# Gate weight low halves in the fast up-projection steps: split moved from a VectorE subtraction to a ScalarE negation plus an accumulating DMA

A Trainium2 kernel in raw Bass, reviewed for correctness before it was run.

## The reference

~~~python
import jax, jax.numpy as jnp
from jax import lax
import numpy as np
D_MODEL = 1024
BATCH = 1
SEQ = 512
DEPTH = 2
N_MIXERS = 2
N_A_LAYERS = (DEPTH + 1) // 2
N_B_LAYERS = DEPTH // 2
CONV_KERNEL = 31
POOL_WINDOWS = (2, 4, 8, 16)
N_POOL_GROUPS = len(POOL_WINDOWS)
POOL_GROUP_DIM = D_MODEL // N_POOL_GROUPS
D_FF = ((8 * D_MODEL // 3 + 127) // 128) * 128
FFN_CONV_KERNEL = 3
RMS_EPS = 1e-6
LN_EPS = 1e-5
kernel_name = "hybrid_conformerconv_msnpool_convffn"
def rmsnorm(x, g):
    xf = x.astype(jnp.float32)
    y = xf * lax.rsqrt(jnp.mean(xf * xf, axis=-1, keepdims=True) + RMS_EPS)
    return (y * g.astype(jnp.float32)).astype(x.dtype)
def layernorm(x, g, b):
    xf = x.astype(jnp.float32)
    mu = jnp.mean(xf, axis=-1, keepdims=True)
    var = jnp.mean(jnp.square(xf - mu), axis=-1, keepdims=True)
    y = (xf - mu) * lax.rsqrt(var + LN_EPS)
    return (y * g.astype(jnp.float32) + b.astype(jnp.float32)).astype(x.dtype)
def causal_dwconv(x, w, b):
    k, c = w.shape
    y = lax.conv_general_dilated(
        x, w[:, None, :].astype(x.dtype),
        window_strides=(1,), padding=((k - 1, 0),),
        dimension_numbers=("NWC", "WIO", "NWC"),
        feature_group_count=c)
    return y + b
def conformer_conv_module(h, w_pw1, b_pw1, w_dw, b_dw, ln_g, ln_b, w_pw2, b_pw2):
    d = h.shape[-1]
    a = jnp.einsum("bsd,de->bse", h, w_pw1) + b_pw1
    u = a[..., :d] * jax.nn.sigmoid(a[..., d:])
    u = causal_dwconv(u, w_dw, b_dw)
    u = jax.nn.silu(layernorm(u, ln_g, ln_b))
    return jnp.einsum("bsd,de->bse", u, w_pw2) + b_pw2
def multiscale_pool_mixer(h, w_grp, b_grp, scale):
    bsz, s, d = h.shape
    hf = h.astype(jnp.float32)
    cs = jnp.concatenate(
        [jnp.zeros((bsz, 1, d), jnp.float32), lax.cumsum(hf, axis=1)], axis=1)
    t = jnp.arange(s)
    outs = []
    for g, w in enumerate(POOL_WINDOWS):
        sl = slice(g * POOL_GROUP_DIM, (g + 1) * POOL_GROUP_DIM)
        c = cs[..., sl]
        lagged = jnp.pad(c[:, : s + 1 - w], ((0, 0), (w - 1, 0), (0, 0)))
        win_sum = c[:, 1:] - lagged
        cnt = jnp.minimum(t + 1, w).astype(jnp.float32)[None, :, None]
        outs.append(win_sum / cnt - hf[..., sl])
    pooled = jnp.stack(outs, axis=2).astype(h.dtype)
    mixed = jnp.einsum("bsgc,gce->bsge", pooled, w_grp).reshape(bsz, s, d)
    return scale * (mixed + b_grp)
def conv_ffn(h, w_up, w_dw, b_dw, w_down):
    up = jnp.einsum("bsd,df->bsf", h, w_up)
    act, gate = up[..., :D_FF], up[..., D_FF:]
    act = causal_dwconv(act, w_dw, b_dw)
    return jnp.einsum("bsf,fd->bsd", jax.nn.silu(act) * gate, w_down)
def setup_inputs(seed: int = 0) -> dict:
    key = jax.random.key(seed)
    ks = jax.random.split(key, 24)
    f32 = jnp.float32
    D, G, Cg = D_MODEL, N_POOL_GROUPS, POOL_GROUP_DIM
    nrm = lambda k, shape, sc: jax.random.normal(k, shape, f32) * sc
    gain = lambda k, shape: 1.0 + 0.05 * jax.random.normal(k, shape, f32)
    return {
        "x": jax.random.normal(ks[0], (BATCH, SEQ, D), f32),
        "norm_mix": gain(ks[1], (DEPTH, D)),
        "norm_ffn": gain(ks[2], (DEPTH, D)),
        "conv_w_pw1": nrm(ks[3], (N_A_LAYERS, D, 2 * D), D ** -0.5),
        "conv_b_pw1": nrm(ks[4], (N_A_LAYERS, 2 * D), 0.02),
        "conv_w_dw": nrm(ks[5], (N_A_LAYERS, CONV_KERNEL, D), CONV_KERNEL ** -0.5),
        "conv_b_dw": nrm(ks[6], (N_A_LAYERS, D), 0.02),
        "conv_ln_g": gain(ks[7], (N_A_LAYERS, D)),
        "conv_ln_b": nrm(ks[8], (N_A_LAYERS, D), 0.02),
        "conv_w_pw2": nrm(ks[9], (N_A_LAYERS, D, D), D ** -0.5),
        "conv_b_pw2": nrm(ks[10], (N_A_LAYERS, D), 0.02),
        "pool_w": nrm(ks[11], (N_B_LAYERS, G, Cg, Cg), Cg ** -0.5),
        "pool_b": nrm(ks[12], (N_B_LAYERS, D), 0.02),
        "pool_scale": gain(ks[13], (N_B_LAYERS, D)),
        "ffn_w_up": nrm(ks[14], (DEPTH, D, 2 * D_FF), D ** -0.5),
        "ffn_w_dw": nrm(ks[15], (DEPTH, FFN_CONV_KERNEL, D_FF), FFN_CONV_KERNEL ** -0.5),
        "ffn_b_dw": nrm(ks[16], (DEPTH, D_FF), 0.02),
        "ffn_w_down": nrm(ks[17], (DEPTH, D_FF, D), D_FF ** -0.5),
        "final_norm": gain(ks[18], (D,)),
    }
def reference(x, norm_mix, norm_ffn, conv_w_pw1, conv_b_pw1, conv_w_dw, conv_b_dw,
              conv_ln_g, conv_ln_b, conv_w_pw2, conv_b_pw2, pool_w, pool_b, pool_scale,
              ffn_w_up, ffn_w_dw, ffn_b_dw, ffn_w_down, final_norm):
    ia, ib = 0, 0
    for i in range(DEPTH):
        h = rmsnorm(x, norm_mix[i])
        if i % N_MIXERS == 0:
            x = x + conformer_conv_module(
                h, conv_w_pw1[ia], conv_b_pw1[ia], conv_w_dw[ia], conv_b_dw[ia],
                conv_ln_g[ia], conv_ln_b[ia], conv_w_pw2[ia], conv_b_pw2[ia])
            ia += 1
        else:
            x = x + multiscale_pool_mixer(h, pool_w[ib], pool_b[ib], pool_scale[ib])
            ib += 1
        h = rmsnorm(x, norm_ffn[i])
        x = x + conv_ffn(h, ffn_w_up[i], ffn_w_dw[i], ffn_b_dw[i], ffn_w_down[i])
    return rmsnorm(x, final_norm)
_drawn_inputs = setup_inputs
def setup_inputs(seed=0):
    import zlib
    import numpy as np
    out = dict(_drawn_inputs(seed))
    spreads = {}
    factors = {'conv_b_pw1': 4.253,
     'conv_ln_b': 5.035,
     'conv_b_pw2': 3.193,
     'pool_b': 4.289,
     'ffn_b_dw': 4.644}
    for name, (base, spread) in spreads.items():
        noise = np.random.default_rng([zlib.crc32(name.encode()), seed]).standard_normal(out[name].shape)
        drawn = base * np.exp(spread * noise) if base else spread * noise
        out[name] = __import__('jax').numpy.asarray(drawn.astype(out[name].dtype))
    for name, factor in factors.items():
        out[name] = (out[name] * factor).astype(out[name].dtype)
    return out
~~~

## The kernel before

This version passed the check below.

Parts that the change does not touch are left out, as marked.

~~~python
import concourse.bass as bass
from concourse import mybir
from contextlib import ExitStack
P = 128
D = 1024
T = 512
FF = 2816
KD = D // P
KF = FF // P
UNIT = 8 * 2 * P
PART = UNIT // 4
PARTS = 4
DOWN_K = KF // 2
DOWN_UNIT = DOWN_K * P
POOL_UNIT = 2 * 2 * 2 * P
TAPS = 31
PAD = TAPS - 1
WINDOWS = (2, 4, 8, 16)
GROUP = D // len(WINDOWS)
BLOCKS = T // P
HT = T // 2
BAND = 3 * P
START = 16
BAND_COLS = len(WINDOWS) * (BAND + START)
RMS_EPS = 1e-6
LN_EPS = 1e-5
DEPTH = 2
PW1_STEPS = 4
PW2_STEPS = 2
UP_STEPS = KF // 2
DOWN_STEPS = KD
PLAIN = 4
FAST = UP_STEPS - PLAIN
UNIT_HALF = UNIT // 2
KH = KD // 2
EARLY = 6
LATE = KF - EARLY
LATE_GROUPS = {6: 4, 10: 8, 14: 12, 18: 14, 20: 16}
ORDER = (1, 5, 6, 3, 7, 2, 4)
PRODUCTS = len(ORDER)
PLACE = {product: n for n, product in enumerate(ORDER)}
RING = 4
TURNS = ((1, None), (5, None), (None, 0), (6, None), (None, 1), (3, None), (None, 2), (7, None), (None, 3),
         (2, None), (None, 4), (4, None), (None, 5), (None, 6), (None, 7))
MIXED = {5: 0, 6: 1, 7: 2, 4: 3}
M_PW1 = 0
M_PW2 = M_PW1 + PW1_STEPS
M_UP = [M_PW2 + PW2_STEPS, 0]
M_DOWN = [M_UP[0] + PLAIN, 0]
M_POOL = M_DOWN[0] + DOWN_STEPS
# ... lines 51 to 57 left out
COL = {}
# ... lines 59 to 64 left out
N_COLS = _at
N_FIRST = COL["w_dw"]
CONV_TILES, SUM_PAIRS = (2, 3, 6, 7), (0, 2)
QUADS = 4
QUAD = P // QUADS
PHASES, PARTS_OF_TAPS = 2, 2
HALF_TAPS = (TAPS + 1) // 2
OFFSETS = HALF_TAPS + PHASES - 1
ENTRIES = (OFFSETS + PHASES - 1) * PARTS_OF_TAPS
SPAN = (PAD + T + 2) // PHASES
TP = T // PHASES
LAG = HALF_TAPS // PHASES
BANK_SUM = 4
BANK_IDLE = 3
NEAR_TILES = (0, 1, 2)
NEAR_SCALE = KD / len(NEAR_TILES)
BANK_MEAN, BANK_DEV, BANK_DEV_SQ, BANK_DELTA, BANK_WARM, BANK_HALF = 3, 2, 3, 6, 5, 7
STAGED = 2
PIECES = (QUADS - STAGED) * PHASES * PARTS_OF_TAPS
CENTRED_AT = 20
SIDE_TAPS = 3
SUM_STEPS = 2 * TAPS + 1 - SIDE_TAPS
BANK_LOW, BANK_EDGE, BANKS_GATE = 4, 5, ((6, 7), (2, 3))
BANKS_LAST = [(1, 4, 5), (2, 6, 7)]
BANKS_ACC = (4, 5)
BANKS_PW1 = [(0, 2), (6, 0), (2, 6), (6, 0)]
BANKS_CONV = ((0, 1, 2, 3), (2, 3, 6, 7), (0, 1, 2, 3), (6, 7, 0, 1))
BANKS_MAP = [(2, 3), (5, 6), (7, 0), (2, 3)]
BANKS_WINDOW = (4, 1, 5, 6, 7, 4, 5, 6)
def build(nc, x_in, vecs, ident_in, band_in, w_pw1, w_pw2, w_up, w_down, w_pool, out):
    f32, f32r = mybir.dt.float32, mybir.dt.float32r
    ALU, ACT = mybir.AluOpType, mybir.ActivationFunctionType
    MUL, ADD, SUB = ALU.mult, ALU.add, ALU.subtract
    ctx = ExitStack()
    with ctx:
# ... lines 100 to 123 left out
        U_HI = at[0]
        u_hi = place("u_hi", [P, EARLY, T], f32r)
        U_LO = at[0]
        u_lo = place("u_lo", [P, KF, T], f32r)
        u_sum = place("u_sum", [P, KF, T], f32, U_LO)
        SIDE_AT = at[0]
        late_hi = place("late_hi", [P, LATE, T], f32r)
        H_HI = at[0]
        h_hi = place("h_hi", [P, KD, T], f32r)
        H_LO = at[0]
        h_lo = place("h_lo", [P, KD, T], f32r)
        W_RAW = at[0]
        w_raw = [place(f"w_raw{s}", [P, UNIT], f32) for s in range(2)]
        RING_AT = at[0]
# ... lines 138 to 147 left out
        ACT_IN = at[0]
        act_in = place("act_in", [P, 2, 2 + T], f32)
        Y_AT = at[0]
# ... lines 151 to 199 left out
        bank = [ctx.enter_context(nc.psum_tensor(f"bank{b}", [P, T], f32)) for b in range(8)]
        def sem(name):
            return ctx.enter_context(nc.semaphore(name))
# ... lines 203 to 230 left out
        dev_summed, squares_summed, delta_mm, var_step, centred = sem("dev_summed"), sem("squares_summed"), sem("delta_mm"), sem("var_step"), sem("centred")
        mean_squared, delta_copied = sem("mean_squared"), sem("delta_copied")
        normed, swished, v_rounded, v_split = sem("normed"), sem("swished"), sem("v_rounded"), sem("v_split")
        tap2_done, tap1_done, conv3_done = sems("tap2_done"), sems("tap1_done"), sems("conv3_done")
        silu_done, act_scaled = sems("silu_done"), sems("act_scaled")
        u_rounded, u_split = sems("u_rounded"), sems("u_split")
        near_loaded, far_loaded = sems("near_loaded"), sems("far_loaded")
        sum1, sum2, sum3, sum4 = sem("sum1"), sem("sum2"), sem("sum3"), sem("sum4")
        op_rounded, op_split, product_done = sem("op_rounded"), sem("op_split"), sem("product_done")
        gate_rounded, gate_split, gate_done = sem("gate_rounded"), sem("gate_split"), sem("gate_done")
        first_copied, second_copied, fifth_copied, low_copied = sem("first_copied"), sem("second_copied"), sem("fifth_copied"), sem("low_copied")
        corner_added, edge_added, gate_used = sem("corner_added"), sem("edge_added"), sems("gate_used")
        late_rounded, late_split = sem("late_rounded"), sem("late_split")
        h_scaled, mixed_added, mixed_rounded, mixed_split = sem("h_scaled"), sem("mixed_added"), sem("mixed_rounded"), sem("mixed_split")
        as_is_rounded, as_is_split = sem("as_is_rounded"), sem("as_is_split")
        band_loaded, band_rounded, first_rounded, pool_vecs = sem("band_loaded"), sem("band_rounded"), sem("first_rounded"), sem("pool_vecs")
        shifted = sem("shifted")
        map_mm, map_rounded, map_split = sem("map_mm"), sem("map_rounded"), sem("map_split")
        window_mm, start_scaled, start_added = sem("window_mm"), sem("start_scaled"), sem("start_added")
# ... lines 250 to 256 left out
        def chunk(tensor, c):
            return flat(tensor[:, bass.ds(c, 1), :])
        def as_f32(ap):
            return ap.bitcast(f32)
        def by_phase(ap):
# ... lines 262 to 264 left out
        def gather(queue, n, q):
            for p in range(PHASES):
                for h in range(PARTS_OF_TAPS):
                    queue.dma_start(gathered[n][quad(q), h, PHASES - 1 - p, :], stage[n][quad(PARTS_OF_TAPS * p + h), q, LAG * h:LAG * h + TP]).then_inc(part_gathered[n], 16)
        def raw_block(half, tile):
            return w_raw[0][:, half * UNIT_HALF:(half + 1) * UNIT_HALF].rearrange("p (k t c) -> p k t c", k=KH, t=2)[:, :, tile, :]
        def step_of(layer, i):
            return FAST * layer + i - PLAIN
        def job(layer, i, n):
# ... lines 274 to 288 left out
        def _(sp):
# ... lines 290 to 304 left out
            def load_step(source, first, m, columns):
                for s in range(2):
                    sp.wait_ge(w_split[s], m)
                    sp.dma_start(w_raw[s][:, 0:columns], source[first + s]).then_inc(raw_loaded[s], 16)
            sp.dma_start(w_raw[1][:, :], w_pw1[0]).then_inc(raw_loaded[1], 16)
            sp.dma_start(par[:, N_FIRST:N_COLS], vecs[:, N_FIRST:N_COLS]).then_inc(taps_loaded, 16)
            sp.dma_start(ident[:, :], ident_in).then_inc(ident_loaded, 16)
            with sp.Fori(1, PW1_STEPS) as i:
                for s in range(2):
                    sp.wait_ge(w_split[s], M_PW1 + i)
                    sp.dma_start(w_raw[s][:, :], w_pw1[2 * i + 1 - s]).then_inc(raw_loaded[s], 16)
            load_step(w_pw2, 0, M_PW2, UNIT)
            for n in range(len(CONV_TILES)):
# ... lines 318 to 321 left out
            for layer in range(DEPTH):
                if layer == 1:
                    for t in range(2):
                        sp.wait_ge(gate_used[t], FAST)
                    sp.dma_start(band_raw[:, :], band_in).then_inc(band_loaded, 16)
                    load_step(w_pool, 0, M_POOL, POOL_UNIT)
                for i in range(PLAIN):
                    load_step(w_up, 2 * i + 2 * UP_STEPS * layer, M_UP[layer] + i, UNIT)
                for i in range(PLAIN, UP_STEPS):
                    before, source = step_of(layer, i), 2 * (i + UP_STEPS * layer)
                    for u in range(2):
                        if i == PLAIN:
                            sp.wait_ge(w_split[u], M_UP[layer] + PLAIN)
                        elif u == 0:
                            sp.wait_ge(sum3, before)
                            sp.wait_ge(op_split, job(layer, i - 1, PLACE[1]) + 1)
                        else:
                            sp.wait_ge(gate_split, 2 * before - 1)
                        sp.dma_start(w_raw[u][:, 0:UNIT_HALF], w_up[source + u][:, 0:UNIT_HALF]).then_inc(near_loaded[u], 16)
                    for u in range(2):
                        if i > PLAIN and u == 0:
                            sp.wait_ge(op_split, job(layer, i - 1, PLACE[4]) + 1)
                        elif i > PLAIN:
                            sp.wait_ge(gate_split, 2 * before)
                        sp.dma_start(w_raw[u][:, UNIT_HALF:UNIT], w_up[source + u][:, UNIT_HALF:UNIT]).then_inc(far_loaded[u], 16)
                sp.wait_ge(sum3, FAST * (layer + 1))
                sp.wait_ge(op_split, FAST * (layer + 1) * PRODUCTS)
                sp.dma_start(w_raw[0][:, 0:DOWN_UNIT], w_down[2 * DOWN_STEPS * layer]).then_inc(raw_loaded[0], 16)
                sp.wait_ge(gate_split, 2 * FAST * (layer + 1))
                sp.dma_start(w_raw[1][:, 0:DOWN_UNIT], w_down[1 + 2 * DOWN_STEPS * layer]).then_inc(raw_loaded[1], 16)
                with sp.Fori(1, DOWN_STEPS) as e:
                    load_step(w_down, 2 * e + 2 * DOWN_STEPS * layer, M_DOWN[layer] + e, DOWN_UNIT)
            for h in range(2):
                for c in range(0, KD, 1 + h):
                    sp.wait_ge(out_ready, KD // 2 * h + c // 2 + 1)
                    sp.dma_start(out[:, c, h * HT:(h + 1) * HT], out_sb[:, c, h * HT:(h + 1) * HT]).then_inc(out_stored, 16)
            sp.wait_ge(out_stored, 16 * 2 * KD)
        @block.gpsimd
        def _(pool):
            def split_late(layer, c):
                pool.wait_ge(late_rounded, LATE * layer + c + 1)
                nc.gpsimd.tensor_tensor(u_lo[:, EARLY + c, :], u_sum[:, EARLY + c, :], as_f32(late_hi[:, c, :]), SUB).then_inc(late_split, 1)
            nc.gpsimd.memset(ones[:, :], 1.0).then_inc(consts_set, 1)
            nc.gpsimd.memset(mean_w[:, :], NEAR_SCALE / D).then_inc(consts_set, 1)
            nc.gpsimd.memset(eps[:, 0:1], RMS_EPS).then_inc(consts_set, 1)
            nc.gpsimd.memset(eps[:, 1:2], LN_EPS).then_inc(consts_set, 1)
            nc.gpsimd.memset(act_in[:, :, 0:2], 0.0).then_inc(consts_set, 1)
            nc.gpsimd.memset(glu[:, :, 0:PAD], 0.0).then_inc(consts_set, 1)
            nc.gpsimd.memset(glu_even[:, :, 0:PAD], 0.0).then_inc(consts_set, 1)
            nc.gpsimd.memset(glu_even[:, :, PAD + T:PAD + T + 2], 0.0).then_inc(consts_set, 1)
            nc.gpsimd.memset(bias_out[:, :, :], 0.0).then_inc(consts_set, 1)
            for p in range(PHASES):
                nc.gpsimd.memset(minus[:, p, :].bitcast(f32), 0.0).then_inc(consts_set, 1)
            pool.wait_ge(consts_set, 9 + PHASES)
            for p in range(PHASES):
                nc.gpsimd.memset(minus[:, p, PARTS_OF_TAPS * p * QUAD:(PARTS_OF_TAPS * p + 1) * QUAD].bitcast(f32), -1.0 / QUAD).then_inc(consts_set, 1)
# ... lines 378 to 380 left out
            def split(s, m):
                pool.wait_ge(w_rounded[s], m + 1)
                nc.gpsimd.tensor_tensor(w_lo[s][:, :], w_raw[s][:, :], as_f32(w_hi[s][:, :]), SUB).then_inc(w_split[s], 1)
            def split_even(n):
                pool.wait_ge(even_rounded, n + 1)
                nc.gpsimd.tensor_tensor(even_lo[:, n, :, :], by_phase(glu_even[:, n % 2, :]), as_f32(even_hi[:, n, :, :]), SUB).then_inc(even_split, 1)
            def build_lo(n):
                nc.gpsimd.tensor_tensor(block_lo[:, n * ENTRIES:(n + 1) * ENTRIES, :], quad_mask[:, :].unsqueeze(1).broadcast_to([P, ENTRIES, QUAD]),
                                        as_f32(tap_lo[:, n, :]).unsqueeze(2).broadcast_to([P, ENTRIES, QUAD]), MUL).then_inc(lo_built, 1)
            def add_parts(n):
                pool.wait_ge(part_gathered[n], 16 * (STAGED if n else QUADS) * PHASES * PARTS_OF_TAPS)
                if n:
                    pool.wait_ge(pieces_moved, PIECES * n)
                nc.gpsimd.tensor_tensor(by_phase(conv_out[:, CONV_TILES[n], :]), gathered[n][:, 0, :, :], gathered[n][:, 1, :, :], ADD).then_inc(conv_added, 1)
            pool.wait_ge(w_split[0], M_PW1 + 2)
            pool.wait_ge(taps_rounded, 1)
            nc.gpsimd.tensor_tensor(tap_lo[:, :, :], tap_pad[:, :, :, :].rearrange("p n i h -> p n (i h)"), as_f32(tap_hi[:, :, :]), SUB).then_inc(taps_split, 1)
            split(1, M_PW1 + 1)
            pool.wait_ge(taps_split, 1)
            build_lo(0)
            build_lo(1)
# ... lines 402 to 409 left out
            for k in range(1, SIDE_TAPS):
                for t in range(2):
                    pool.wait_ge(side_ready, 2 * k + t + 1)
                    if k > 1:
                        pool.wait_ge(side_added, 2 * (k - 2) + t + 1)
                    nc.gpsimd.tensor_tensor(side_sum[t], side_sum[t], side_product[t], ADD).then_inc(side_added, 1)
            for t in range(2):
                pool.wait_ge(tap_step[t], TAPS)
            nc.gpsimd.tensor_tensor(near_sum, conv_out[:, 0, :], conv_out[:, 1, :], ADD).then_inc(near_added, 1)
            add_parts(0)
            pool.wait_ge(conv_added, 1)
            pool.wait_ge(near_added, 1)
            nc.gpsimd.tensor_tensor(near_sum, near_sum, conv_out[:, 2, :], ADD).then_inc(near_added, 1)
            pool.wait_ge(summed, KD + 1)
            pool.wait_ge(stat_mm, 1)
            nc.gpsimd.memset(sumsq[:, :], 0.0).then_inc(summed, 1)
            split(0, M_PW2)
            pool.wait_ge(near_copied, 1)
            for t in range(2):
                pool.wait_ge(side_added, 2 * (SIDE_TAPS - 2) + t + 1)
                nc.gpsimd.tensor_tensor(side_sum[t], side_sum[t], near_mean, SUB).then_inc(side_centred, 1)
            for c in range(3):
                nc.gpsimd.tensor_tensor(conv_out[:, c, :], conv_out[:, c, :], near_mean, SUB).then_inc(dev_early, 1)
            split_even(2)
            split_even(3)
            def add_square(c):
                pool.wait_ge(dev_squared, c + 1)
                if c > 1:
                    pool.wait_ge(squares_early, c - 1)
                nc.gpsimd.tensor_tensor(dev_sq[:, 0, :], dev_sq[:, 0, :], dev_sq[:, c, :], ADD).then_inc(squares_early, 1)
            add_square(1)
            add_square(2)
            split(1, M_PW2)
            add_parts(1)
            add_square(3)
            add_parts(2)
            pool.wait_ge(conv_added, 3)
            nc.gpsimd.tensor_tensor(dev_sq[:, 6, :], conv_out[:, 6, :], conv_out[:, 6, :], MUL).then_inc(sixth_squared, 1)
            for c in range(KD):
                pool.wait_ge(v_rounded, c + 2)
                nc.gpsimd.tensor_tensor(v_lo[:, c, :], conv_out[:, c, :], as_f32(v_hi[:, c, :]), SUB).then_inc(v_split, 1)
            for c in range(LATE):
                split_late(0, c)
            pool.wait_ge(w_rounded[0], M_UP[1] + 1)
            nc.gpsimd.tensor_tensor(up_lo[:, :], w_raw[0][:, :], as_f32(up_hi[:, :]), SUB).then_inc(w_split[0], 1)
            plain = band[:, 0:len(WINDOWS) * BAND].rearrange("p (g c) -> p g c", g=len(WINDOWS))
            starts = band[:, len(WINDOWS) * BAND:BAND_COLS].rearrange("p (g c) -> p g c", g=len(WINDOWS))
            pool.wait_ge(band_rounded, 1)
            nc.gpsimd.tensor_tensor(band_first[:, :, 0:START], as_f32(plain[:, :, P:P + START]), as_f32(starts), ADD).then_inc(first_rounded, 1)
            for c in range(LATE):
                split_late(1, c)
        CONSTS = 10 + 2 * PHASES + max(WINDOWS) - 1
        @block.scalar
        def _(act):
            def round_unit(s, m, columns):
                act.wait_ge(raw_loaded[s], 16 * (m + 1))
                act.wait_ge(unit_done[s], m)
                nc.scalar.activation(w_hi[s][:, 0:columns], w_raw[s][:, 0:columns], ACT.Copy).then_inc(w_rounded[s], 1)
            def round_x(c, norm, s_index, t, hi=h_hi):
                act.wait_ge(summed, s_index)
                nc.scalar.activation(sq[:, t, :], chunk(x_res, c), ACT.Square).then_inc(squared, 1)
                if norm is not None:
                    nc.scalar.activation(chunk(hi, c), chunk(x_res, c), ACT.Copy, scale=col(norm, c)).then_inc(h_rounded, 1)
            def root(n):
                act.wait_ge(stat_mm, n + 1)
                nc.scalar.activation(rms[:, :], bank[BANK_SUM][:, :], ACT.Sqrt, scale=1.0 / D, bias=eps[:, 0:1]).then_inc(root_done, 1)
            act.wait_ge(consts_set, CONSTS)
            nc.scalar.activation(warm[:, :], eps[:, 0:1], ACT.Copy)
# ... lines 478 to 480 left out
            def round_in(c):
                act.wait_ge(x_loaded[(0, 1, 2, 2, 3, 3, 4, 4)[c]], 16)
                nc.scalar.activation(h_hi[:, c, :], x_res[:, c, :], ACT.Copy, scale=col("mix0", c)).then_inc(h_rounded, 1)
            def round_part(n):
                act.wait_ge(part_loaded[n] if n < PARTS - 1 else raw_loaded[0], 16)
                at_part = slice(n * PART, (n + 1) * PART)
                nc.scalar.activation(w_hi[0][:, at_part], w_raw[0][:, at_part], ACT.Copy).then_inc(part_rounded if n < PARTS - 1 else w_rounded[0], 1)
            for n, tiles in enumerate(((0,), (1, 2), (3, 4), (5,))):
                for c in tiles:
# ... lines 490 to 495 left out
            act.wait_ge(raw_loaded[1], 16)
            nc.scalar.activation(w_hi[1][:, :], w_raw[1][:, :], ACT.Copy).then_inc(w_rounded[1], 1)
            for c in range(2, KD):
                square_in(c)
# ... lines 500 to 665 left out
            def round_as_is(layer, n):
                act.wait_ge(h_scaled, KD * layer + KH * (n + 1))
                nc.scalar.activation(as_is[n][:, :, 0, :, :], as_is_whole[n][:, :, 1, :, :], ACT.Copy).then_inc(as_is_rounded, 1)
            def round_op(layer, i, n):
                product, slot, step = ORDER[n], job(layer, i, n) % RING, step_of(layer, i) + 1
                slot_free(act, layer, i, n)
                if product in (1, 2, 4):
                    act.wait_ge((near_loaded if product == 1 else far_loaded)[0], 16 * step)
                    source = raw_block(0 if product == 1 else 1, 1 if product == 4 else 0)
                else:
                    act.wait_ge({5: sum1, 6: sum2, 7: sum3, 3: sum4}[product], step)
                    source = ring_sum[slot][:, :, :]
                nc.scalar.activation(ring_hi[slot][:, :, :], source, ACT.Copy).then_inc(op_rounded, 1)
            def round_gate(layer, i, half):
                step, at_half = step_of(layer, i), slice(half * UNIT_HALF, (half + 1) * UNIT_HALF)
                act.wait_ge((far_loaded if half else near_loaded)[1], 16 * (step + 1))
                if i == PLAIN:
                    act.wait_ge(unit_done[1], M_UP[layer] + PLAIN)
                else:
                    act.wait_ge(gate_done, 2 * step - 1 + half)
                nc.scalar.activation(w_hi[1][:, at_half], w_raw[1][:, at_half], ACT.Copy).then_inc(gate_rounded, 1)
            def copy_first(layer, i):
                act.wait_ge(product_done, job(layer, i, PLACE[1]) + 1)
                if step_of(layer, i):
                    act.wait_ge(edge_added, step_of(layer, i))
                nc.scalar.activation(first_two[:, 0:HT], bank[BANK_LOW][:, 0:HT], ACT.Copy).then_inc(first_copied, 1)
            def copy_fifth(layer, i):
                act.wait_ge(product_done, job(layer, i, PLACE[5]) + 1)
                if step_of(layer, i):
                    act.wait_ge(corner_added, step_of(layer, i))
                nc.scalar.activation(fifth, bank[BANK_EDGE][:, HT:T], ACT.Copy).then_inc(fifth_copied, 1)
            def copy_second(layer, i):
                act.wait_ge(product_done, job(layer, i, PLACE[6]) + 1)
                nc.scalar.activation(first_two[:, HT:T], bank[BANK_LOW][:, 0:HT], ACT.Copy).then_inc(second_copied, 1)
            def copy_low(layer, i):
                act.wait_ge(product_done, job(layer, i, PLACE[4]) + 1)
                act.wait_ge(conv3_done[1], UP_STEPS * layer + i)
                nc.scalar.activation(act_in[:, 1, 2:2 + HT], bank[BANK_LOW][:, 0:HT], ACT.Copy).then_inc(low_copied, 1)
            def round_late(layer, c):
                act.wait_ge(product_done, job(layer, UP_STEPS - 1, PLACE[(5, 6, 7, 4)[c // 4]]) + 1)
                if EARLY + c < 2 * PLAIN:
                    act.wait_ge(drained[2 + c % 2], DRAINED_UP[layer] + PLAIN)
                else:
                    act.wait_ge(gate_used[c % 2], step_of(layer, (EARLY + c) // 2) + 1)
                nc.scalar.activation(late_hi[:, c, :], u_sum[:, EARLY + c, :], ACT.Copy).then_inc(late_rounded, 1)
            def fast_step(layer, i):
# ... lines 712 to 823 left out
        def _(dve):
            V = nc.vector
# ... lines 826 to 976 left out
            for j in range(PW2_STEPS):
                for s in range(2):
                    for t in range(2):
                        c = 4 * j + 2 * s + t
                        dve.wait_ge(unit_done[s], M_PW2 + j + 1)
                        V.scalar_tensor_tensor(x_res[:, c, :], bank[2 * s + t][:, :], col("b_pw2", c), x_res[:, c, :], ADD, ADD).then_inc(x_updated, 1)
                    for t in range(2):
                        c = 4 * j + 2 * s + t
                        split_x(c, "ffn0", H_PW2 + c, Q_PW2 + c, S_PW2 + c, t, f_hi, f_lo)
                    split_unit(s, M_PW2 + j + 1, UNIT)
            def conv_rest(layer, i, t):
                w, done = COL["ffn_dw"] + 4 * (layer * KF + 2 * i + t), UP_STEPS * layer + i + 1
                dve.wait_ge(tap2_done[t], done)
                V.scalar_tensor_tensor(y[:, t, :], act_in[:, t, 1:1 + T], par[:, w + 1:w + 2], y[:, t, :], MUL, ADD).then_inc(tap1_done[t], 1)
                dve.wait_ge(tap1_done[t], done)
                V.scalar_tensor_tensor(y[:, t, :], act_in[:, t, 0:T], par[:, w:w + 1], y[:, t, :], MUL, ADD).then_inc(conv3_done[t], 1)
            def plain_step(layer, i):
                m = M_UP[layer]
# ... lines 995 to 1006 left out
                for t in range(2):
                    dve.wait_ge(silu_done[t], UP_STEPS * layer + i + 1)
                    V.tensor_tensor(y[:, t, :], y[:, t, :], rms[:, :], MUL).then_inc(act_scaled[t], 1)
                for t in range(2):
                    dve.wait_ge(act_scaled[t], PLAIN * layer + i + 1)
                    dve.wait_ge(unit_done[1], m + i + 1)
                    V.tensor_tensor(y[:, t, :] if i < EARLY // 2 else u_sum[:, 2 * i + t, :], bank[2 + t][:, :], y[:, t, :], MUL).then_inc(drained[2 + t], 1)
                if i < PLAIN - 1:
                    split_unit(1, m + i + 1, UNIT)
                else:
                    split_gate(layer, PLAIN, 0)
                for t in range(2 if i < EARLY // 2 else 0):
                    dve.wait_ge(u_rounded[t], EARLY // 2 * layer + i + 1)
                    V.tensor_tensor(u_lo[:, 2 * i + t, :], y[:, t, :], as_f32(u_hi[:, 2 * i + t, :]), SUB).then_inc(u_split[t], 1)
                behind_gate(layer, i)
            def before_gate(layer, i):
                if i == 0:
                    scale_h(layer, 0, 2)
                if i == 1:
                    add_mixed(layer, 5)
# ... lines 1027 to 1035 left out
            def behind_gate(layer, i):
                if i == 0:
                    scale_h(layer, 2, KD)
                if i == 1:
                    add_mixed(layer, 7)
                    add_mixed(layer, 4)
                    split_mixed(layer, 5)
                    split_mixed(layer, 6)
                if i == 2:
                    split_as_is(layer, 1)
                    split_mixed(layer, 7)
                    split_mixed(layer, 4)
                if i == PLAIN - 1:
                    split_gate(layer, PLAIN, 1)
            def scale_h(layer, first, last):
                norm = "ffn0" if layer == 0 else "ffn1"
                for c in range(first, last):
                    V.scalar_tensor_tensor(as_is_whole[c // KH][:, :, 1, c % KH, :], x_res[:, c, :].rearrange("p (h t) -> p h t", h=2), col(norm, c), rms[:, :].rearrange("p (h t) -> p h t", h=2), MUL, MUL).then_inc(h_scaled, 1)
            def split_as_is(layer, n):
                dve.wait_ge(as_is_rounded, 2 * layer + n + 1)
                dve.wait_ge(mixed_added, 4 * (layer + 1))
                V.tensor_tensor(as_is[n][:, :, 1, :, :], as_is_whole[n][:, :, 1, :, :], as_f32(as_is[n][:, :, 0, :, :]), SUB).then_inc(as_is_split, 1)
            def add_mixed(layer, product):
                near, far = [[whole[:, half, 1, :, :] for half in range(2)] for whole in as_is_whole]
# ... lines 1060 to 1063 left out
                a, b = {5: (near[1], near[0]), 6: (far[1], whole[0]), 7: (far[1], near[1]), 4: (far[0], whole[1])}[product]
                V.tensor_tensor(whole[MIXED[product]], a, b, SUB).then_inc(mixed_added, 1)
            def split_mixed(layer, product):
                n = MIXED[product]
                dve.wait_ge(mixed_rounded, 4 * layer + n + 1)
                dve.wait_ge(mixed_added, 4 * (layer + 1))
                V.tensor_tensor(mixed[n][:, 1, :, :], mixed_whole[n][:, :, :], as_f32(mixed[n][:, 0, :, :]), SUB).then_inc(mixed_split, 1)
            def add_weights(layer, i, product):
                n, step = PLACE[product], step_of(layer, i)
                slot_free(dve, layer, i, n)
                dst, one, two = [ring_sum[job(layer, i, m) % RING][:, :, :] for m in (n, PLACE[5], PLACE[6])]
                if product == 5:
                    dve.wait_ge(near_loaded[0], 16 * (step + 1))
                    dve.wait_ge(far_loaded[0], 16 * (step + 1))
                    V.tensor_tensor(dst, raw_block(0, 1), raw_block(1, 1), ADD).then_inc(sum1, 1)
                if product == 6:
                    dve.wait_ge(sum1, step + 1)
                    V.tensor_tensor(dst, one, raw_block(0, 0), SUB).then_inc(sum2, 1)
                if product == 3:
                    dve.wait_ge(sum2, step + 1)
                    V.tensor_tensor(dst, raw_block(1, 0), two, SUB).then_inc(sum4, 1)
                if product == 7:
                    V.tensor_tensor(dst, raw_block(0, 0), raw_block(0, 1), SUB).then_inc(sum3, 1)
            def split_op(layer, i, product):
                n = PLACE[product]
                slot, step = job(layer, i, n) % RING, step_of(layer, i)
                dve.wait_ge(op_rounded, job(layer, i, n) + 1)
                if product == 5:
                    dve.wait_ge(sum2, step + 1)
                if product == 6:
                    dve.wait_ge(sum4, step + 1)
                source = {1: raw_block(0, 0), 2: raw_block(1, 0), 4: raw_block(1, 1)}.get(product, ring_sum[slot][:, :, :])
                V.tensor_tensor(ring_lo[slot][:, :, :], source, as_f32(ring_hi[slot][:, :, :]), SUB).then_inc(op_split, 1)
            def split_gate(layer, i, half):
                at_half = slice(half * UNIT_HALF, (half + 1) * UNIT_HALF)
                dve.wait_ge(gate_rounded, 2 * step_of(layer, i) + half + 1)
                V.tensor_tensor(w_lo[1][:, at_half], w_raw[1][:, at_half], as_f32(w_hi[1][:, at_half]), SUB).then_inc(gate_split, 1)
            def use_gate(layer, i, t):
                dve.wait_ge(silu_done[t], UP_STEPS * layer + i + 1)
                dve.wait_ge(gate_done, 2 * (step_of(layer, i) + 1))
                V.tensor_tensor(u_sum[:, 2 * i + t, :], gate_bank(i, t)[:, :], y[:, t, :], MUL).then_inc(gate_used[t], 1)
            def fast_step(layer, i):
                last, after = i == UP_STEPS - 1, step_of(layer, i) + 1
                if i > PLAIN:
                    use_gate(layer, i - 1, 0)
                    split_gate(layer, i, 1)
                    use_gate(layer, i - 1, 1)
                add_weights(layer, i, 7)
                split_op(layer, i, 7)
                split_op(layer, i, 2)
                split_op(layer, i, 4)
                dve.wait_ge(product_done, job(layer, i, PLACE[7]) + 1)
                dve.wait_ge(fifth_copied, after)
                if not last:
                    split_op(layer, i + 1, 1)
                V.tensor_tensor(act_in[:, 1, 2 + HT:2 + T], bank[BANK_LOW][:, 0:HT], fifth, ADD).then_inc(corner_added, 1)
                if not last:
                    add_weights(layer, i + 1, 5)
                dve.wait_ge(product_done, job(layer, i, PLACE[2]) + 1)
                dve.wait_ge(second_copied, after)
                V.tensor_tensor(act_in[:, 0, 2:2 + T], bank[BANK_EDGE][:, :], first_two, ADD).then_inc(edge_added, 1)
                if not last:
                    add_weights(layer, i + 1, 6)
                    split_op(layer, i + 1, 5)
                    split_gate(layer, i + 1, 0)
                conv_rest(layer, i, 0)
                if last:
                    split_unit(0, M_DOWN[layer], DOWN_UNIT)
                else:
                    add_weights(layer, i + 1, 3)
                    split_op(layer, i + 1, 6)
                conv_rest(layer, i, 1)
                if not last:
                    split_op(layer, i + 1, 3)
# ... lines 1138 to 1141 left out
            def down_step(layer, j, columns):
                m = M_DOWN[layer]
                for t in range(len(columns)):
                    e = 2 * j + t
                    split_unit(0, m + e + 1, columns[t])
                    dve.wait_ge(unit_done[1], m + e + 1)
                    V.tensor_tensor(chunk(x_res, e), bank[t][:, :], chunk(x_res, e), ADD).then_inc(x_updated, 1)
                    if len(columns) == 1:
                        split_unit(1, m + e + 1, columns[t])
# ... lines 1151 to 1153 left out
                    if layer == 0:
                        dve.wait_ge(h_split, H_DOWN + e + 1)
                        V.tensor_scalar(chunk(x_res, e), chunk(x_res, e), pool_shift[:, bass.ds(e, 1)], None, ADD).then_inc(shifted, 1)
                    split_unit(1, m + e + 1, columns[t])
            for layer in range(DEPTH):
                if layer == 1:
# ... lines 1160 to 1163 left out
                    def split_maps(group):
                        for j in range(BLOCKS):
                            dve.wait_ge(map_rounded, BLOCKS * group + j // 2 * 2 + 2)
                            at_group = slice(group * GROUP, (group + 1) * GROUP)
                            V.scalar_tensor_tensor(map_lo[:, j, at_group], map_bank(group, j), root_tok[:, j:j + 1], as_f32(map_hi[:, j, at_group]), MUL, SUB).then_inc(map_split, 1)
                    def split_updated(c):
                        dve.wait_ge(h_rounded, H_POOL + c + 1)
# ... lines 1171 to 1228 left out
        def _(pe):
            M = nc.tensor
# ... lines 1231 to 1444 left out
            def product(layer, i, which):
# ... lines 1446 to 1453 left out
                if which == 1 and step:
                    pe.wait_ge(low_copied, step)
                if which == 5 and step:
                    pe.wait_ge(edge_added, step)
                if which == 6:
                    pe.wait_ge(first_copied, step + 1)
                if which == 7:
                    pe.wait_ge(second_copied, step + 1)
                if which == 3:
                    pe.wait_ge(fifth_copied, step + 1)
                if which == 4:
                    pe.wait_ge(corner_added, step + 1)
                half = slice(HT, T) if which in (5, 3) else slice(0, HT)
                dst = bank[BANK_LOW if which in (1, 6, 7, 4) else BANK_EDGE][:, half]
# ... lines 1468 to 1478 left out
            def gate_chunk(layer, i, k):
                step = step_of(layer, i)
                if k == 0:
                    if i == PLAIN:
                        pe.wait_ge(as_is_split, 2 * (layer + 1))
                    if i == PLAIN + 1:
                        wait_drained((2, 3), DRAINED_UP[layer] + PLAIN)
                    if step > 1:
                        for t in range(2):
                            pe.wait_ge(gate_used[t], step - 1)
                if k % KH == 0:
                    pe.wait_ge(gate_split, 2 * step + k // KH + 1)
                hi, lo = [as_is[k // KH][:, :, part, k % KH, :] for part in range(2)]
                for t in range(2):
                    at_w, dst = (2 * k + t) * P, gate_bank(i, t)[:, :]
                    a, b = w_hi[1][:, at_w:at_w + P], w_lo[1][:, at_w:at_w + P]
                    M.matmul(dst, a, hi, start=k == 0, stop=False, skip_group_check=True)
                    M.matmul(dst, a, lo, start=False, stop=False, skip_group_check=True)
                    last = M.matmul(dst, b, hi, start=False, stop=k == KD - 1, skip_group_check=True)
                if k % KH == KH - 1:
                    last.then_inc(gate_done, 1)
            def stat_early(h):
                for b in range(2):
# ... lines 1502 to 1618 left out
def kernel(**inputs):
# ... lines 1620 to 1644 left out
    args = [nc.dram_tensor(k, v.shape, mybir.dt.float32, kind="ExternalInput").ap() for k, v in arrays.items()]
    out = nc.dram_tensor("out", (P, KD, T), mybir.dt.float32, kind="ExternalOutput").ap()
# ... lines 1647 to 1650 left out
~~~

## The change

In the fast steps of the up projection, the low part of each gate weight half was computed on VectorE as `w_raw[1] - w_hi[1]`, which put two 1024-column two-input passes per step on the busiest engine. The change has ScalarE write the negated, float32r-rounded weight into `w_lo[1]`. A GpSimd-issued DMA with `accum_op=ADD` then adds the original weight from DRAM, leaving the rounding remainder. SP now frees `w_raw[1]` on the new semaphore `gate_negated`, and TensorE waits on `gate_split` in units of 16.

~~~diff
--- before.py
+++ after.py
@@ -236,9 +236,9 @@
         u_rounded, u_split = sems("u_rounded"), sems("u_split")
         near_loaded, far_loaded = sems("near_loaded"), sems("far_loaded")
         sum1, sum2, sum3, sum4 = sem("sum1"), sem("sum2"), sem("sum3"), sem("sum4")
         op_rounded, op_split, product_done = sem("op_rounded"), sem("op_split"), sem("product_done")
-        gate_rounded, gate_split, gate_done = sem("gate_rounded"), sem("gate_split"), sem("gate_done")
+        gate_rounded, gate_negated, gate_split, gate_done = sem("gate_rounded"), sem("gate_negated"), sem("gate_split"), sem("gate_done")
         first_copied, second_copied, fifth_copied, low_copied = sem("first_copied"), sem("second_copied"), sem("fifth_copied"), sem("low_copied")
         corner_added, edge_added, gate_used = sem("corner_added"), sem("edge_added"), sems("gate_used")
         late_rounded, late_split = sem("late_rounded"), sem("late_split")
         h_scaled, mixed_added, mixed_rounded, mixed_split = sem("h_scaled"), sem("mixed_added"), sem("mixed_rounded"), sem("mixed_split")
@@ -335,20 +335,20 @@
                         elif u == 0:
                             sp.wait_ge(sum3, before)
                             sp.wait_ge(op_split, job(layer, i - 1, PLACE[1]) + 1)
                         else:
-                            sp.wait_ge(gate_split, 2 * before - 1)
+                            sp.wait_ge(gate_negated, 2 * before - 1)
                         sp.dma_start(w_raw[u][:, 0:UNIT_HALF], w_up[source + u][:, 0:UNIT_HALF]).then_inc(near_loaded[u], 16)
                     for u in range(2):
                         if i > PLAIN and u == 0:
                             sp.wait_ge(op_split, job(layer, i - 1, PLACE[4]) + 1)
                         elif i > PLAIN:
-                            sp.wait_ge(gate_split, 2 * before)
+                            sp.wait_ge(gate_negated, 2 * before)
                         sp.dma_start(w_raw[u][:, UNIT_HALF:UNIT], w_up[source + u][:, UNIT_HALF:UNIT]).then_inc(far_loaded[u], 16)
                 sp.wait_ge(sum3, FAST * (layer + 1))
                 sp.wait_ge(op_split, FAST * (layer + 1) * PRODUCTS)
                 sp.dma_start(w_raw[0][:, 0:DOWN_UNIT], w_down[2 * DOWN_STEPS * layer]).then_inc(raw_loaded[0], 16)
-                sp.wait_ge(gate_split, 2 * FAST * (layer + 1))
+                sp.wait_ge(gate_negated, 2 * FAST * (layer + 1))
                 sp.dma_start(w_raw[1][:, 0:DOWN_UNIT], w_down[1 + 2 * DOWN_STEPS * layer]).then_inc(raw_loaded[1], 16)
                 with sp.Fori(1, DOWN_STEPS) as e:
                     load_step(w_down, 2 * e + 2 * DOWN_STEPS * layer, M_DOWN[layer] + e, DOWN_UNIT)
             for h in range(2):
@@ -357,8 +357,12 @@
                     sp.dma_start(out[:, c, h * HT:(h + 1) * HT], out_sb[:, c, h * HT:(h + 1) * HT]).then_inc(out_stored, 16)
             sp.wait_ge(out_stored, 16 * 2 * KD)
         @block.gpsimd
         def _(pool):
+            def split_gate(layer, i, half):
+                step, at_half = step_of(layer, i), slice(half * UNIT_HALF, (half + 1) * UNIT_HALF)
+                pool.wait_ge(gate_negated, 2 * step + half + 1)
+                pool.dma_start(w_lo[1][:, at_half], w_up[2 * (i + UP_STEPS * layer) + 1][:, at_half], accum_op=ADD).then_inc(gate_split, 16)
             def split_late(layer, c):
                 pool.wait_ge(late_rounded, LATE * layer + c + 1)
                 nc.gpsimd.tensor_tensor(u_lo[:, EARLY + c, :], u_sum[:, EARLY + c, :], as_f32(late_hi[:, c, :]), SUB).then_inc(late_split, 1)
             nc.gpsimd.memset(ones[:, :], 1.0).then_inc(consts_set, 1)
@@ -447,16 +451,22 @@
             nc.gpsimd.tensor_tensor(dev_sq[:, 6, :], conv_out[:, 6, :], conv_out[:, 6, :], MUL).then_inc(sixth_squared, 1)
             for c in range(KD):
                 pool.wait_ge(v_rounded, c + 2)
                 nc.gpsimd.tensor_tensor(v_lo[:, c, :], conv_out[:, c, :], as_f32(v_hi[:, c, :]), SUB).then_inc(v_split, 1)
+            for i in range(PLAIN, UP_STEPS):
+                for half in range(2):
+                    split_gate(0, i, half)
             for c in range(LATE):
                 split_late(0, c)
             pool.wait_ge(w_rounded[0], M_UP[1] + 1)
             nc.gpsimd.tensor_tensor(up_lo[:, :], w_raw[0][:, :], as_f32(up_hi[:, :]), SUB).then_inc(w_split[0], 1)
             plain = band[:, 0:len(WINDOWS) * BAND].rearrange("p (g c) -> p g c", g=len(WINDOWS))
             starts = band[:, len(WINDOWS) * BAND:BAND_COLS].rearrange("p (g c) -> p g c", g=len(WINDOWS))
             pool.wait_ge(band_rounded, 1)
             nc.gpsimd.tensor_tensor(band_first[:, :, 0:START], as_f32(plain[:, :, P:P + START]), as_f32(starts), ADD).then_inc(first_rounded, 1)
+            for i in range(PLAIN, UP_STEPS):
+                for half in range(2):
+                    split_gate(1, i, half)
             for c in range(LATE):
                 split_late(1, c)
         CONSTS = 10 + 2 * PHASES + max(WINDOWS) - 1
         @block.scalar
@@ -683,8 +693,9 @@
                     act.wait_ge(unit_done[1], M_UP[layer] + PLAIN)
                 else:
                     act.wait_ge(gate_done, 2 * step - 1 + half)
                 nc.scalar.activation(w_hi[1][:, at_half], w_raw[1][:, at_half], ACT.Copy).then_inc(gate_rounded, 1)
+                nc.scalar.activation(w_lo[1][:, at_half], w_raw[1][:, at_half], ACT.Copy, scale=-1.0).then_inc(gate_negated, 1)
             def copy_first(layer, i):
                 act.wait_ge(product_done, job(layer, i, PLACE[1]) + 1)
                 if step_of(layer, i):
                     act.wait_ge(edge_added, step_of(layer, i))
@@ -1012,10 +1023,8 @@
                     dve.wait_ge(unit_done[1], m + i + 1)
                     V.tensor_tensor(y[:, t, :] if i < EARLY // 2 else u_sum[:, 2 * i + t, :], bank[2 + t][:, :], y[:, t, :], MUL).then_inc(drained[2 + t], 1)
                 if i < PLAIN - 1:
                     split_unit(1, m + i + 1, UNIT)
-                else:
-                    split_gate(layer, PLAIN, 0)
                 for t in range(2 if i < EARLY // 2 else 0):
                     dve.wait_ge(u_rounded[t], EARLY // 2 * layer + i + 1)
                     V.tensor_tensor(u_lo[:, 2 * i + t, :], y[:, t, :], as_f32(u_hi[:, 2 * i + t, :]), SUB).then_inc(u_split[t], 1)
                 behind_gate(layer, i)
@@ -1044,10 +1053,8 @@
                 if i == 2:
                     split_as_is(layer, 1)
                     split_mixed(layer, 7)
                     split_mixed(layer, 4)
-                if i == PLAIN - 1:
-                    split_gate(layer, PLAIN, 1)
             def scale_h(layer, first, last):
                 norm = "ffn0" if layer == 0 else "ffn1"
                 for c in range(first, last):
                     V.scalar_tensor_tensor(as_is_whole[c // KH][:, :, 1, c % KH, :], x_res[:, c, :].rearrange("p (h t) -> p h t", h=2), col(norm, c), rms[:, :].rearrange("p (h t) -> p h t", h=2), MUL, MUL).then_inc(h_scaled, 1)
@@ -1093,21 +1100,16 @@
                 if product == 6:
                     dve.wait_ge(sum4, step + 1)
                 source = {1: raw_block(0, 0), 2: raw_block(1, 0), 4: raw_block(1, 1)}.get(product, ring_sum[slot][:, :, :])
                 V.tensor_tensor(ring_lo[slot][:, :, :], source, as_f32(ring_hi[slot][:, :, :]), SUB).then_inc(op_split, 1)
-            def split_gate(layer, i, half):
-                at_half = slice(half * UNIT_HALF, (half + 1) * UNIT_HALF)
-                dve.wait_ge(gate_rounded, 2 * step_of(layer, i) + half + 1)
-                V.tensor_tensor(w_lo[1][:, at_half], w_raw[1][:, at_half], as_f32(w_hi[1][:, at_half]), SUB).then_inc(gate_split, 1)
             def use_gate(layer, i, t):
                 dve.wait_ge(silu_done[t], UP_STEPS * layer + i + 1)
                 dve.wait_ge(gate_done, 2 * (step_of(layer, i) + 1))
                 V.tensor_tensor(u_sum[:, 2 * i + t, :], gate_bank(i, t)[:, :], y[:, t, :], MUL).then_inc(gate_used[t], 1)
             def fast_step(layer, i):
                 last, after = i == UP_STEPS - 1, step_of(layer, i) + 1
                 if i > PLAIN:
                     use_gate(layer, i - 1, 0)
-                    split_gate(layer, i, 1)
                     use_gate(layer, i - 1, 1)
                 add_weights(layer, i, 7)
                 split_op(layer, i, 7)
                 split_op(layer, i, 2)
@@ -1124,9 +1126,8 @@
                 V.tensor_tensor(act_in[:, 0, 2:2 + T], bank[BANK_EDGE][:, :], first_two, ADD).then_inc(edge_added, 1)
                 if not last:
                     add_weights(layer, i + 1, 6)
                     split_op(layer, i + 1, 5)
-                    split_gate(layer, i + 1, 0)
                 conv_rest(layer, i, 0)
                 if last:
                     split_unit(0, M_DOWN[layer], DOWN_UNIT)
                 else:
@@ -1486,9 +1487,9 @@
                     if step > 1:
                         for t in range(2):
                             pe.wait_ge(gate_used[t], step - 1)
                 if k % KH == 0:
-                    pe.wait_ge(gate_split, 2 * step + k // KH + 1)
+                    pe.wait_ge(gate_split, 16 * (2 * step + k // KH + 1))
                 hi, lo = [as_is[k // KH][:, :, part, k % KH, :] for part in range(2)]
                 for t in range(2):
                     at_w, dst = (2 * k + t) * P, gate_bank(i, t)[:, :]
                     a, b = w_hi[1][:, at_w:at_w + P], w_lo[1][:, at_w:at_w + P]
~~~

## The check

The check is the build for the chip, then a run in the instruction-level simulator with its race detector on. The run must end, and the outputs must be finite and agree with the reference within bounds. The ways it can end:

A. it passes
B. a data race: two accesses to the same memory (SBUF, PSUM or DRAM) that nothing orders, a PSUM bank conflict among them
C. a semaphore race: a wait that different increments can meet, or an increment or clear that is not ordered with a wait and can change what the wait sees
D. deadlock or hang: instructions wait on each other for ever, whether the build finds the cycle, the simulator stops, or the run times out
E. NaN or inf turns up in an output or on the way
F. wrong values: finite, but they differ from the reference by more than the check allows
G. a read of memory that was never written or still holds another tile's data, or an access out of bounds
H. the build refuses the kernel: no space, an operand or instruction that the hardware rules do not allow, or a check of the builder such as low-precision accumulation
I. the chip stops the program with an error

## The review, before the run

**`gate_split` as a DMA semaphore (least trusted).** Before, one engine raised it by 1 per half, so counts arrived in order. Now each half is a separate DMA, `pool.dma_start(w_lo[1][:, at_half], ..., accum_op=ADD).then_inc(gate_split, 16)`, and both halves of every step share the semaphore.

The reader is `pe.wait_ge(gate_split, 16 * (2 * step + k // KH + 1))`. By the Trainium skill's page "DMA: Bandwidth & Descriptors", a DMA's 16 is the sum of independent engine completions. Two DMAs in flight on one semaphore can together meet a wait meant for the first. DMAs of one queue are not ordered in completion either.

Can two be in flight? At step 0, `round_gate(layer, PLAIN, 0)` and `(…, 1)` each wait only for their load and `unit_done[1]`. Pool issues half 0 at `gate_negated >= 1` and half 1 at `>= 2`. Neither `split_gate` nor `round_gate` waits for `gate_split >= 16` first. TensorE's wait for 16 can therefore be met by, say, 10 increments of half 0 and 6 of half 1.

In later steps `round_gate` waits `gate_done >= 2 * step - 1 + half`. For half 1 that is the end of the previous step, which says nothing about this step's half 0. For half 0 of step s+1 it is 2s+1, meaning half 0 of step s is consumed; half 1 of step s may still be landing. Hidden ScalarE order could close some of these pairs, for example if `copy_second` came first, but hardly the pair at `PLAIN`.

The rest of the kernel avoids this pattern. `near_loaded` and `far_loaded` are separate per half, `part_loaded[n]` is separate per part, and shared counters such as `part_gathered[n]` and `out_stored` are awaited only at their total.

**`w_hi[1]`.** Its write raises `gate_rounded`, which no shown line awaits any more. TensorE reaches it through `gate_negated`, from the next ScalarE instruction. This leans on in-order completion in ScalarE, as `gate_done` already does on TensorE. Probably accepted.

**`w_raw[1]` reuse.** Counts are right. After step `before - 1`, half 0 gives `2 * before - 1` and half 1 gives `2 * before`. The load of the down weights waits for `2 * FAST * (layer + 1)`, which is 14 and 28 with FAST = 7. The first activation's read is covered only by ScalarE order, as above.

**`w_lo[1]` reuse.** ScalarE overwrites a half after `gate_done >= 2 * step - 1 + half`, so TensorE's reads have ended, and those followed the old DMA. At `PLAIN`, `unit_done[1]` covers the plain unit. Pool waits for `gate_negated` before accumulating, so the DMA's read of its destination follows ScalarE's write.

**Final counts.** There are 14 DMAs per layer, so `gate_split` ends at 448. The largest wait is 16 * (2 * 13 + 2) = 448. Safe.

**Deadlock.** Pool now issues all 14 gate DMAs before `split_late`. The shown `gate_negated` chain depends on loads and `gate_done`, not on `late_split`. The layer-1 band work stays ahead of that layer's gates. VectorE only loses waits. Safe.

**Indices.** `w_up[2 * (i + UP_STEPS * layer) + 1][:, at_half]` equals SP's `source + 1`, with the same columns. Rows of 1024 elements are below the 2048 limit for accumulation.

**Numerics and dtype.** The value is `-round(w) + w`, the same remainder as before, if the add is done in fp32. `w_lo` is very likely float32r, so this DMA both casts and accumulates; both features belong to the GpSimd queue. A source rounded before the add would cancel the low part to zero, and the builder might refuse the combination. Nothing shown settles either.

**NaN and unwritten memory.** ScalarE writes the whole half before the accumulate reads it. Safe.

The forecast rests on the shared DMA semaphore: a correct total, but no protection for the intermediate waits.

Chances: A 19%, B 9%, C 50%, D 3%, E 1%, F 6%, G 1%, H 10%, I 1%.

Forecast: C.

## The result

The version failed with a semaphore race.

~~~text
SemaphoreRace: PE (I-6126) waits for semaphore $214 gate_split >= 16, which can be met by Pool (I-595) (incremented it to 16) and also by Pool (I-597) (incremented it to 32): on hardware the wait may pass after either.
~~~

## The repair

A later version passed the same check. Against the failing version:

~~~diff
--- before.py
+++ after.py
@@ -231,19 +231,19 @@
         dev_summed, squares_summed, delta_mm, var_step, centred = sem("dev_summed"), sem("squares_summed"), sem("delta_mm"), sem("var_step"), sem("centred")
         mean_squared, delta_copied = sem("mean_squared"), sem("delta_copied")
         normed, swished, v_rounded, v_split = sem("normed"), sem("swished"), sem("v_rounded"), sem("v_split")
         tap2_done, tap1_done, conv3_done = sems("tap2_done"), sems("tap1_done"), sems("conv3_done")
         silu_done, act_scaled = sems("silu_done"), sems("act_scaled")
         u_rounded, u_split = sems("u_rounded"), sems("u_split")
         near_loaded, far_loaded = sems("near_loaded"), sems("far_loaded")
         sum1, sum2, sum3, sum4 = sem("sum1"), sem("sum2"), sem("sum3"), sem("sum4")
         op_rounded, op_split, product_done = sem("op_rounded"), sem("op_split"), sem("product_done")
-        gate_rounded, gate_negated, gate_split, gate_done = sem("gate_rounded"), sem("gate_negated"), sem("gate_split"), sem("gate_done")
+        gate_rounded, gate_negated, gate_split, gate_done = sem("gate_rounded"), sem("gate_negated"), sems("gate_split"), sem("gate_done")
         first_copied, second_copied, fifth_copied, low_copied = sem("first_copied"), sem("second_copied"), sem("fifth_copied"), sem("low_copied")
         corner_added, edge_added, gate_used = sem("corner_added"), sem("edge_added"), sems("gate_used")
         late_rounded, late_split = sem("late_rounded"), sem("late_split")
         h_scaled, mixed_added, mixed_rounded, mixed_split = sem("h_scaled"), sem("mixed_added"), sem("mixed_rounded"), sem("mixed_split")
         as_is_rounded, as_is_split = sem("as_is_rounded"), sem("as_is_split")
         band_loaded, band_rounded, first_rounded, pool_vecs = sem("band_loaded"), sem("band_rounded"), sem("first_rounded"), sem("pool_vecs")
         shifted = sem("shifted")
         map_mm, map_rounded, map_split = sem("map_mm"), sem("map_rounded"), sem("map_split")
         window_mm, start_scaled, start_added = sem("window_mm"), sem("start_scaled"), sem("start_added")
@@ -355,19 +355,19 @@
                 for c in range(0, KD, 1 + h):
                     sp.wait_ge(out_ready, KD // 2 * h + c // 2 + 1)
                     sp.dma_start(out[:, c, h * HT:(h + 1) * HT], out_sb[:, c, h * HT:(h + 1) * HT]).then_inc(out_stored, 16)
             sp.wait_ge(out_stored, 16 * 2 * KD)
         @block.gpsimd
         def _(pool):
             def split_gate(layer, i, half):
                 step, at_half = step_of(layer, i), slice(half * UNIT_HALF, (half + 1) * UNIT_HALF)
                 pool.wait_ge(gate_negated, 2 * step + half + 1)
-                pool.dma_start(w_lo[1][:, at_half], w_up[2 * (i + UP_STEPS * layer) + 1][:, at_half], accum_op=ADD).then_inc(gate_split, 16)
+                pool.dma_start(w_lo[1][:, at_half], w_up[2 * (i + UP_STEPS * layer) + 1][:, at_half], accum_op=ADD).then_inc(gate_split[half], 16)
             def split_late(layer, c):
                 pool.wait_ge(late_rounded, LATE * layer + c + 1)
                 nc.gpsimd.tensor_tensor(u_lo[:, EARLY + c, :], u_sum[:, EARLY + c, :], as_f32(late_hi[:, c, :]), SUB).then_inc(late_split, 1)
             nc.gpsimd.memset(ones[:, :], 1.0).then_inc(consts_set, 1)
             nc.gpsimd.memset(mean_w[:, :], NEAR_SCALE / D).then_inc(consts_set, 1)
             nc.gpsimd.memset(eps[:, 0:1], RMS_EPS).then_inc(consts_set, 1)
             nc.gpsimd.memset(eps[:, 1:2], LN_EPS).then_inc(consts_set, 1)
             nc.gpsimd.memset(act_in[:, :, 0:2], 0.0).then_inc(consts_set, 1)
             nc.gpsimd.memset(glu[:, :, 0:PAD], 0.0).then_inc(consts_set, 1)
@@ -1482,19 +1482,19 @@
                 if k == 0:
                     if i == PLAIN:
                         pe.wait_ge(as_is_split, 2 * (layer + 1))
                     if i == PLAIN + 1:
                         wait_drained((2, 3), DRAINED_UP[layer] + PLAIN)
                     if step > 1:
                         for t in range(2):
                             pe.wait_ge(gate_used[t], step - 1)
                 if k % KH == 0:
-                    pe.wait_ge(gate_split, 16 * (2 * step + k // KH + 1))
+                    pe.wait_ge(gate_split[k // KH], 16 * (step + 1))
                 hi, lo = [as_is[k // KH][:, :, part, k % KH, :] for part in range(2)]
                 for t in range(2):
                     at_w, dst = (2 * k + t) * P, gate_bank(i, t)[:, :]
                     a, b = w_hi[1][:, at_w:at_w + P], w_lo[1][:, at_w:at_w + P]
                     M.matmul(dst, a, hi, start=k == 0, stop=False, skip_group_check=True)
                     M.matmul(dst, a, lo, start=False, stop=False, skip_group_check=True)
                     last = M.matmul(dst, b, hi, start=False, stop=k == KD - 1, skip_group_check=True)
                 if k % KH == KH - 1:
                     last.then_inc(gate_done, 1)
~~~

## Why

**The fault.** Two accumulating DMAs that can be in flight together raise one semaphore, and TensorE waits for an intermediate value of it.

- Producer: `pool.dma_start(w_lo[1][:, at_half], ..., accum_op=ADD).then_inc(gate_split, 16)`, called for both halves of every fast step.
- Waiter: `pe.wait_ge(gate_split, 16 * (2 * step + k // KH + 1))`.

**The arithmetic.** The message names a wait for 16. That value occurs only where `2 * step + k // KH` is 0, so at layer 0, `i == PLAIN` (step 0), `k == 0`. Pool's first two gate DMAs are half 0 and half 1 of that step. They bring the count to 16 and 32, the values printed for I-595 and I-597.

**Why nothing orders the second DMA behind the wait.**

1. Pool issues half 1 at `gate_negated >= 2`. It does not wait for half 0 to land.
2. ScalarE's second negation is the last instruction of `round_gate(layer, PLAIN, 1)`. That call waits for `far_loaded[1]` and, in the `i == PLAIN` branch, for `unit_done[1]`, as half 0's call does. It waits for nothing that TensorE does after its wait at `k == 0`.
3. The report shows that no left-out ScalarE order closes the pair either. Both DMAs may be outstanding when TensorE reaches the wait, and increments of either can meet it.

In the passing version the split was a VectorE instruction that raised `gate_split` by 1 per half, and the same scheme of intermediate waits passed. Moving the increments to DMAs removed the completion order on which that scheme stood.

**Other waits of the same kind.** By the shown lines, the wait for 32 is open too. Half 0 of step 1 needs `gate_done >= 1`, which TensorE raises at `k == 3`, before its wait at `k == 4`. The wait for 48 is open as well, because the `gate_done` value that half 1 of step 1 needs, 2, is raised at the end of step 0. The tool printed one report, so whether it would flag these is not run. ScalarE's order in the left-out part of `fast_step` could close some of them.

**The repair.** All three changed lines belong to the cure: `sems("gate_split")`, `.then_inc(gate_split[half], 16)` and `pe.wait_ge(gate_split[k // KH], 16 * (step + 1))`. Each half now has its own semaphore, and the next DMA on each lies behind the previous wait:

- Half 0 of step 1 needs `gate_negated >= 3`. Its `round_gate` waits for `gate_done >= 1`, which a TensorE matmul raises after the wait for `gate_split[0] >= 16`.
- Half 1 of step 1 needs `gate_negated >= 4` and so `gate_done >= 2`, which comes after the wait for `gate_split[1] >= 16`.
- In general, half h of step s + 1 within a layer needs `gate_done >= 2s + 1 + h`, the end of half h of step s.

At most one DMA per semaphore is thus outstanding at its wait. Totals agree: 14 DMAs per half over both layers give 224, and the last wait is 16 * (13 + 1) = 224. At the layer boundary the order runs through `unit_done[1]`, whose producers are left out; the pass covers it.

This cures the race and does not merely silence the check. The DMA itself, its dtypes and the use of `gate_negated` stayed as they were and passed.

## On a chip

It could go wrong there too: the page "DMA: Bandwidth & Descriptors" says each of the 16 engines posts its own +1 and reports stale data on trn2 when two DMAs in flight shared a semaphore, so the wait for 16 can pass before half 0 has fully landed. By the code, entries of `w_lo[1]` not yet accumulated still hold the negated weight, so the `b, hi` product would cancel the `a, hi` product there and the gate would come out grossly wrong. No chip run is shown.

## The review in hindsight

The review forecast C and placed the fault where the tool found it: "TensorE's wait for 16 can therefore be met by, say, 10 increments of half 0 and 6 of half 1."

The deciding step was to ask what changed when `.then_inc(gate_split, 1)` on VectorE became `.then_inc(gate_split, 16)` on a DMA, and then to check what holds back half 1 at `PLAIN`. Both `round_gate` calls there wait only for their load and `unit_done[1]`, so only the left-out ScalarE order could have closed the pair. The review called that unlikely, and the report confirmed it. The contrast with `near_loaded`, `far_loaded` and `part_loaded[n]` pointed towards the repair.

The doubts it could not settle were cleared, as far as this check goes, by the repaired version, which kept those lines and passed: the cast or accumulate dtype question, and the `w_hi[1]` write covered through `gate_negated`. No flaw shows in the argument for C. The `w_lo[1]` paragraph does take for granted that TensorE's reads followed the old DMA, which holds only if the `gate_split` waits do. It did not spell out the cure, although its list of the kernel's other DMA semaphores contained it.

## What to carry to other kernels

When a producer moves from a compute engine to a DMA, multiplying the waits by 16 is not enough. For each wait, find the later DMAs on the same semaphore and check that the issue of each lies behind that wait, or behind the landing of the DMAs that it counts, through some chain of semaphores; being on the same queue does not order completions. If two can be in flight, consider a semaphore for each in-flight buffer, or a wait for the total of all of them, and repeat the check for the next reuse. Look first at the first trip, where the special-case branch may lack the wait that orders later trips.
